# A change to a kernel

A Trainium2 kernel in raw Bass. Each change is traced through the code before it is run; then its result is given, and at the end why.

## The inputs

From the reference program:

~~~python
D_MODEL = 1024
BATCH = 1
SEQ = 256
DEPTH = 1
CHUNK = 64
D_MIX = D_MODEL
N_GROUPS = 4
GROUP_W = D_MIX // N_GROUPS
HEAD_DIM = 64
FOX_HEADS = GROUP_W // HEAD_DIM
FOX_DH = HEAD_DIM
Q_BLOCK = 128
FOX_BIAS_INIT = 2.0
GDN_HEADS = GROUP_W // HEAD_DIM
GDN_DK = HEAD_DIM
GDN_DV = HEAD_DIM
GDN_CONV = 4
HG_HEADS = GROUP_W // HEAD_DIM
HG_DK = HEAD_DIM
HG_DV = HEAD_DIM
HG_KW = HG_HEADS * HG_DK
GLA_HEADS = GROUP_W // HEAD_DIM
GLA_DV = HEAD_DIM
GLA_DK = HEAD_DIM // 2
GLA_KW = GLA_HEADS * GLA_DK
GLA_RANK = 16
GLA_NORM = 16.0
LA_BLOCK = 16
D_FF = ((8 * D_MODEL // 3 + 255) // 256) * 256
FFN_CONV = 3
EPS = 1e-6
IN_SIZES = (
    3 * GROUP_W, FOX_HEADS,
    3 * GROUP_W, GDN_HEADS, GDN_HEADS, GROUP_W,
    HG_KW, HG_KW, GROUP_W, GROUP_W,
    2 * GLA_KW, GROUP_W, GLA_RANK, GROUP_W,
)
IN_COLS = sum(IN_SIZES)
DEPTH_2 = 2
N_A_LAYERS = DEPTH_2 // 2
N_B_LAYERS = DEPTH_2 - N_A_LAYERS
CONV_WIDTH = 3
N_HEADS = 8
HEAD_DIM_2 = D_MODEL // (2 * N_HEADS)
def setup_inputs(seed=0):
    out = dict(first_inputs(seed))
    for name, value in second_inputs(seed + 1).items():
        if name != "x":
            out[name + "_2"] = value
    return out
def setup_inputs(seed=0):
    import zlib
    import numpy as np
    out = dict(_drawn_inputs(seed))
    spreads = {}
    factors = {'fox_b_f': 67.952, 'gla_b_gk': 3.324, 'ffn_conv_b': 2.87, 'g_pre_ple_2': 4.64}
    for name, (base, spread) in spreads.items():
        noise = np.random.default_rng([zlib.crc32(name.encode()), seed]).standard_normal(out[name].shape)
        drawn = base * np.exp(spread * noise) if base else spread * noise
        out[name] = jnp.asarray(drawn.astype(out[name].dtype))
    for name, factor in factors.items():
        out[name] = (out[name] * factor).astype(out[name].dtype)
    return out
~~~

## The kernel

This version passes the check below. Parts that the changes do not touch are left out, as marked.

~~~python
import math
from contextlib import ExitStack
import numpy as np
import concourse.bass as bass
from concourse import mybir
F = mybir.dt.float32
R = mybir.dt.float32r
I32 = mybir.dt.int32
ALU = mybir.AluOpType
ACT = mybir.ActivationFunctionType
AX = mybir.AxisListType.X
P = 128
TOK = 256
TT = TOK // P
D = 1024
KC = D // P
BLK = 2048
RING = 3
# ... lines 19 to 29 left out
STEP = {}
N_BLOCKS = 0
for _name, _n in (("mix_in", 15), ("mix_out", 4), ("ffn0", 3 * PAIRS), ("sc_in", 12), ("sc_out", 4),
                  ("ffn1", 3 * PAIRS), ("ple_proj0", 1), ("ple_gate0", 4), ("att", 12), ("att_out", 4), ("ffn2", 3 * PAIRS), ("ple_proj1", 1), ("ple_gate1", 4)):
    STEP[_name] = N_BLOCKS
# ... lines 35 to 44 left out
MASKS = ("e1", "e2", "e4", "e8", "e16", "e32", "e64", "after", "tri", "ones", "tri_again",
# ... lines 46 to 65 left out
T_PARTS = 5
# ... lines 67 to 71 left out
ONCE = {
# ... lines 73 to 75 left out
    "fox_by_act": ("fox_squares", "fox_rstd", "fox_copied"),
    "gdn_by_dve": ("gdn_sums", "gdn_normed"),
    "fox_by_dve": ("fox_sums", "fox_normed"),
    "decay_by_act": ("decay", "decay_t", "mt_ready"),
    "grams": ("decay_logs", "qk_gram", "decay_turned", "m_turned"),
    "bias_by_act": ("bias_rows", "lambda_exps"),
# ... lines 82 to 92 stand in the diff
BIAS_ROWS = 33
def build(nc, weights, small_in, x_in, masks_in, ident_in, channel_in, row_in, w_gk_in, p_in, table_in,
          onehot_in, last_gain_in, out):
    PER_KEY = N_HEADS * N_DIST
    bias_dram = nc.dram_tensor("bias_by_distance", (N_HEADS, N_DIST), F, kind="Internal").ap()
    bias_by_key = nc.dram_tensor("bias_by_key", (P, PER_KEY), F, kind="Internal").ap()
    with ExitStack() as ctx:
        sems = {}
        def sem(name):
            if name not in sems:
                sems[name] = ctx.enter_context(nc.semaphore(name))
            return sems[name]
# ... lines 105 to 122 left out
        ones_r = sb("ones", [P, P], R)
        ones = ones_r[:, :].bitcast(F)
# ... lines 125 to 209 left out
        PS = ctx.enter_context(nc.psum_tensor("PS", [P, 8, 512], F))
        sq4 = xn.rearrange("p t n -> p (t n)").rearrange("p (b n) -> p b n", b=4)
# ... lines 212 to 236 left out
        sum_y = place([P, 512])
# ... lines 238 to 269 left out
        def half_sign(name):
            at = ("even", "minus_even_plus_odd").index(name)
# ... lines 272 to 295 left out
        def rows_of_chunk(c):
            return slice(c * CHUNK, (c + 1) * CHUNK)
# ... lines 298 to 300 left out
        QUARTERS = [slice(HALF * q, HALF * (q + 1)) for q in range(4)]
# ... lines 302 to 314 left out
        hi_ready, lo_ready, block_used = sem("hi_ready"), sem("lo_ready"), sem("block_used")
        bank_summed, x_chunk = sem("bank_summed"), sem("x_chunk")
# ... lines 317 to 321 left out
        def bank_sum(u, i):
            return sum(SUMS_OF_ROW[:u]) + i
        def y_square(q, i):
            return sum(SQUARES_OF_POST[:q]) + i
        def y_sum(q, i=1):
            return sum(SUMS_OF_POST[:q]) + i
# ... lines 328 to 334 left out
        def _(sp):
            sp.dma_start(channel[:, 0:KC], channel_in[:, 0:KC]).then_inc(sem("gains_loaded"), 16)
            for b in range(4):
                sp.dma_start(x[:, 2 * b:2 * b + 2, :], x_in[:, 2 * b:2 * b + 2, :]).then_inc(sem(f"x_loaded{b}"), 16)
                quarter = slice(b * BLK // 4, (b + 1) * BLK // 4)
# ... lines 340 to 343 left out
            for half, done in enumerate((sem("half_loaded"), raw_loaded[2])):
                part = slice(half * BLK // 2, (half + 1) * BLK // 2)
                sp.dma_start(raw[:, 2, part], weights[1][:, part]).then_inc(done, 16)
# ... lines 347 to 351 left out
            def weights_in_pieces(n):
                sp.wait_ge(lo_ready, n - RING + 1)
                for piece in range(3):
                    rows = slice(32 * piece, 32 * piece + 32)
# ... lines 356 to 378 left out
            for b in range(4):
                t, half = divmod(b, 2)
                sp.wait_ge(x_chunk, 7 * KC + b + 1)
                sp.dma_start(out[t * P:(t + 1) * P, half * 512:(half + 1) * 512], by_quarter[:, b, :]).then_inc(sem("stored"), 16)
            sp.wait_ge(sem("stored"), 16 * 4)
        @block.gpsimd
        def _(pool):
            own, count = sem("pool_own"), [0]
            def link(ins):
                count[0] += 1
                ins.then_inc(own, 1)
                pool.wait_ge(own, count[0])
            pool.memset(eps[:, :], EPS).then_inc(once("eps_set")[0], 1)
            pool.memset(ones[:, :], 1.0).then_inc(once("ones_set")[0], 1)
            pool.memset(zeros_r[:, :].bitcast(F), 0.0).then_inc(once("zeros")[0], 1)
            pool.wait_ge(sem("mix_done"), 1)
            link(pool.memset(table, NEG))
# ... lines 396 to 411 left out
        def _(pe):
# ... lines 413 to 417 left out
            def columns(n0, slot, bank, operand, channel_major=True, middle=(), chunks=None):
                block_ready(n0)
                a_hi, a_lo = operand
                for f in range(2):
# ... lines 422 to 424 left out
                    for k in range(KC):
# ... lines 426 to 434 left out
                        else:
                            tok = slice(f * P, (f + 1) * P)
                            at = slice(k * 256, (k + 1) * 256)
# ... lines 438 to 442 left out
                last.then_inc(block_used, 1)
            def wide_columns(n0, slot, bank):
# ... lines 445 to 451 left out
                last.then_inc(block_used, 1)
            def add(o, lhs, rhs, start=False, stop=False):
                return pe.matmul(o, lhs, rhs, start=start, stop=stop, skip_group_check=True)
            def columns_by_chunk(p, n0, banks, operand):
                a_hi, a_lo = operand
                high, low = [(k, 0) for k in range(KC)], [(k, 1) for k in range(KC)]
                order = [chunk for pair in zip(high, low) for chunk in pair]
                if p in LED:
                    order = high[0:4] + low[0:1] + high[4:5] + low[1:4] + high[5:6] + low[4:6] + high[6:7] + low[6:7] + high[7:8] + low[7:8]
                for k, lo in order:
                    pe.wait_ge(lo_chunk if lo else hi_chunk, chunk_at(p, k))
                    for j, bank in enumerate(banks):
# ... lines 464 to 466 left out
                        for f in range(2):
                            at = k * 256 + f * P
                            o = PS[:, bank, f * TOK:(f + 1) * TOK]
                            if lo:
                                last = add(o, w_hi[:, slot, at:at + P], a_lo[:, k, :], False, k == KC - 1)
                                if k == KC - 1 and f == 1:
                                    last.then_inc(block_used, 1)
# ... lines 474 to 476 left out
            def columns_by_part(n0, bank, low_last, middle, chunks=None):
# ... lines 478 to 490 left out
                if low_last:
# ... lines 492 to 494 left out
                    part(w_hi, True, last=True).then_inc(block_used, 1)
                else:
# ... lines 497 to 499 left out
                    part(w_lo, False, last=True).then_inc(block_used, 1)
            def channel_rows(n0, slot, operand, k0, first, final, bank_of=lambda c: c // 2, signal=True, at_chunk=None,
                             order=range(KC), signals=(1, 3, 5)):
                block_ready(n0)
                a_hi, a_lo = operand
                for c in order:
                    if at_chunk:
                        at_chunk(c)
                    o = PS[:, bank_of(c), (c % 2) * TOK:(c % 2 + 1) * TOK]
                    for kk in range(2):
                        at = kk * D + c * P
                        ws_hi, ws_lo = w_hi[:, slot, at:at + P], w_lo[:, slot, at:at + P]
                        add(o, ws_hi, a_hi[:, k0 + kk, :], first and kk == 0 and c % 2 == 0)
                        add(o, ws_hi, a_lo[:, k0 + kk, :])
                        last = add(o, ws_lo, a_hi[:, k0 + kk, :], False, final and kk == 1)
                    if final and signal and c in signals:
# ... lines 516 to 521 stand in the diff
                channel_rows(n, n % RING, operand, k0, False, True, at_chunk=seven, order=SIX_FIRST, signals=(6, 1, 3, 5))
            def keep_busy(n, bank):
                for _ in range(n):
                    add(PS[:, bank, :], zeros_r[:, 0:P], zeros_r[:, :], True, True)
            def mean_of_x(p, bank, total, by_token=False):
                if p == 0:
                    pe.wait_ge(*once("zeros"))
                pe.wait_ge(sem("x_sum"), p + 1)
                last = add(PS[:, bank, 0:TOK], ones[:, :], total[:, 0:TOK], True, True)
                if by_token:
                    for t in range(TT):
                        last = add(PS[:, bank, TOK + 2 * t:TOK + 2 * t + 2], total[:, t * P:(t + 1) * P], ones[:, 0:2], False, True)
                last.then_inc(sem("x_ms"), 1)
            def mean_of_rounded(p, bank):
                pe.wait_ge(sem("x_sum"), p + 1)
                add(PS[:, bank, 0:TOK], ones_r[:, :], sum_hi[:, :], True)
                add(PS[:, bank, 0:TOK], ones_r[:, :], sum_lo[:, :], False, True).then_inc(sem("x_ms"), 1)
            def mean_of_y(q):
                o = PS[:, 7, 0:TOK]
                pe.wait_ge(sem("y_sum"), y_sum(q))
                if q in (1, 4):
# ... lines 543 to 552 stand in the diff
                o = PS[:, 7, 0:TOK]
                chunk = lambda c: sq4[:, c // 2, (c % 2) * TOK:(c % 2 + 1) * TOK]
                for c in range(KC):
                    if c < 6:
                        pe.wait_ge(sem("y_squares"), y_square(q, c // 2 + 1))
                    else:
                        pe.wait_ge(sem("last_y_squares"), c - 5)
                    last = add(o, ones[:, :], chunk(c), c == 0, c == KC - 1)
                last.then_inc(sem("y_ms"), 1)
            def last_layer(p, q):
                def token_major(slot, operand, k0, b, bank, first, final, high=True, low=True):
                    t, half = divmod(b, 2)
                    tok = slice(t * P, (t + 1) * P)
                    o = PS[:, bank, :]
                    for kk in range(2):
                        at = slice(kk * D + half * 512, kk * D + (half + 1) * 512)
                        hi, lo = (a[:, k0 + kk, tok] for a in operand)
# ... lines 570 to 575 left out
                n = STEP["ple_proj1"]
# ... lines 577 to 583 left out
                last.then_inc(block_used, 1)
                n = STEP["ple_gate1"]
                gate = lambda j, b: token_major((n + j) % RING, operand_of(p + 1), 2 * j, b, b, j == 0, j == 3)
                for j in range(2):
# ... lines 588 to 594 left out
                    last.then_inc(block_used, 1)
                def mean_by_token():
                    pe.wait_ge(sem("x_sum"), p + 2)
                    pe.wait_ge(sem("proj_copied"), 2)
                    for t in range(TT):
                        last = add(PS[:, 4, 2 * t:2 * t + 2], sum_x[:, t * P:(t + 1) * P], ones[:, 0:2], t == 0, True)
                    last.then_inc(sem("x_ms"), 1)
                def turn_x(b):
                    t, half = divmod(b, 2)
                    for c in range(4):
                        last = pe.transpose(PS[:, 4 + b, c * P:(c + 1) * P], x[:, 4 * half + c, t * P:(t + 1) * P], ident[:, :])
# ... lines 606 to 616 left out
                gate(3, 0).then_inc(bank_summed, 1)
                gate(3, 1).then_inc(bank_summed, 1)
# ... lines 619 to 624 left out
                gate(3, 2).then_inc(bank_summed, 1)
                gate(2, 3)
                gate(3, 3).then_inc(bank_summed, 1)
# ... lines 628 to 643 left out
            def first_columns():
                def small_products(k):
                    if k == 0:
                        block_ready(0)
                    at = slice(k * SMALL, (k + 1) * SMALL)
# ... lines 649 to 652 left out
                    if k == KC - 1:
                        last.then_inc(block_used, 1)
                for k in range(KC):
                    if k % 2 == 0 and k < 6:
                        pe.wait_ge(sem("quarter_lo"), k // 2 + 1)
                    for lo in range(2):
# ... lines 659 to 662 left out
                        for f in range(2):
                            at = slice(k * 256 + f * P, k * 256 + (f + 1) * P)
# ... lines 665 to 673 left out
                last.then_inc(block_used, 1)
# ... lines 675 to 687 left out
            def project(n, f, ks=range(KC)):
# ... lines 689 to 696 left out
                tok = slice(f * P, (f + 1) * P)
                for k in ks:
# ... lines 699 to 707 left out
                    else:
                        at = slice(k * 256, (k + 1) * 256)
# ... lines 710 to 713 left out
                if f == 1 and ks[-1] == KC - 1:
                    last.then_inc(block_used, 1)
# ... lines 716 to 782 left out
            def gdn_xcx(lv):
# ... lines 784 to 789 left out
                for u in range(8):
                    for even, odd in (QUARTERS[0:2], QUARTERS[2:4]):
                        mm(block_at(0, u, even), y_gd[odd, u, :], inv_t[odd, u, :])
                        last = mm(block_at(0, u, odd), ident[odd, odd], inv_t[odd, u, :])
# ... lines 794 to 809 left out
            def gdn_state_in(c):
                t, half = divmod(c, 2)
# ... lines 812 to 823 left out
            def gdn_state_out(c):
                t, half = divmod(c, 2)
# ... lines 826 to 1029 left out
            def ffn(f, p):
# ... lines 1031 to 1035 left out
                def triple(n, at, pairs_done, odd):
# ... lines 1037 to 1041 left out
                    channel_rows(n + 2, slot(at + 2), hid[odd], 0, False, False)
# ... lines 1043 to 1048 left out
                channel_rows(n0 + 6, slot(6), hid[0], 0, True, False)
# ... lines 1050 to 1053 left out
                channel_rows(n0 + 31, slot(31), hid[1], 0, False, False)
# ... lines 1055 to 1057 left out
                else:
                    channel_rows(n0 + 32, slot(32), hid[0], 0, False, True)
            ffn(0, 1)
            n0 = STEP["sc_in"]
# ... lines 1062 to 1083 left out
            for j in range(4):
                n = STEP["sc_out"] + j
# ... lines 1086 to 1090 left out
                if j < 3:
                    channel_rows(n, n % RING, (act_hi, act_lo), 2 * j, j == 0, False)
            last_rows(n, (act_hi, act_lo), 0)
            mean_of_y(0)
            def ffn_and_ple(layer, p, q):
# ... lines 1096 to 1105 left out
                n = STEP[f"ple_proj{layer}"]
                channel_rows(n, n % RING, (p_hi, p_lo), 0, True, True, lambda c: 4 + c // 2, False, mean_and_last_chunks)
# ... lines 1108 to 1110 left out
                for j in range(4):
                    n = STEP[f"ple_gate{layer}"] + j
                    pe.wait_ge(hi_chunk, chunk_at(p + 1, 2 * j + 1))
                    pe.wait_ge(lo_chunk, chunk_at(p + 1, 2 * j + 1))
                    channel_rows(n, n % RING, (h_hi, h_lo), 2 * j, j == 0, j == 3, at_chunk=y_read if j == 0 else None)
# ... lines 1116 to 1121 left out
            def logits(h):
# ... lines 1123 to 1125 left out
                for m in range(2):
                    r = slice(64 * m, 64 * m + 64)
# ... lines 1128 to 1160 left out
            n0 = STEP["att"]
# ... lines 1162 to 1190 left out
            for j, hook in enumerate((first_out, second_out, None, None)):
                n = STEP["att_out"] + j
# ... lines 1193 to 1195 left out
                if j < 3:
                    channel_rows(n, n % RING, (h_hi, h_lo), 2 * j, j == 0, False, at_chunk=hook)
# ... lines 1198 to 1201 left out
        def _(act):
            own, count = sem("act_own"), [0]
            def mark(ins):
                count[0] += 1
                ins.then_inc(own, 1)
            def link(ins):
                mark(ins)
                act.wait_ge(own, count[0])
            def split(n, slot, lap, steady=True):
                act.wait_ge(raw_loaded[slot], 16 * lap)
                if steady:
                    act.wait_ge(block_used, n - (RING - 1))
# ... lines 1214 to 1217 left out
            def prepare(p, splits_between=()):
                hi = operand_of(p)[0]
                for b in range(4):
# ... lines 1221 to 1224 left out
                    act.activation(sq4[:, b, :], flat(x[:, 2 * b:2 * b + 2, :]), ACT.Square).then_inc(sem("x_squares"), 1)
                    for n in splits_between[b:b + 1]:
                        ahead(n)
            def prepare_led(p):
# ... lines 1229 to 1232 left out
                def square(b, updates):
                    act.wait_ge(x_chunk, row + updates)
                    act.activation(sq4[:, b, :], flat(x[:, 2 * b:2 * b + 2, :]), ACT.Square).then_inc(sem("x_squares"), 1)
# ... lines 1236 to 1238 left out
                square(1, 4)
                square(0, 5)
                high(5, 6)
                square(2, 6)
                high(6, 7)
                high(7, 8)
                square(3, 8)
            def first_chunks():
                for b in range(4):
# ... lines 1248 to 1250 left out
                    quarter = slice(b * BLK // 4, (b + 1) * BLK // 4)
# ... lines 1252 to 1258 left out
                    act.activation(sq4[:, b, :], flat(x[:, 2 * b:2 * b + 2, :]), ACT.Square).then_inc(sem("x_squares"), 1)
# ... lines 1260 to 1263 left out
            def rstd_x(p, bank, dst, squared=None):
# ... lines 1265 to 1269 left out
                    mark(act.activation(part, PS[:, bank, at:at + n], ACT.Ln, scale=1.0 / D, bias=eps[:, :]))
                    at += n
                act.wait_ge(own, count[0])
                if squared is not None:
                    mark(act.activation(squared, dst, ACT.Exp, scale=-1.0))
                    act.wait_ge(own, count[0])
# ... lines 1276 to 1281 stand in the diff
                for b in range(3):
                    act.wait_ge(bank_summed, bank_sum(u, b + 2))
                    act.activation(sq4[:, b, :], PS[:, b, :], ACT.Square).then_inc(sem("y_squares"), 1)
                act.wait_ge(block_used, n_used)
                act.activation(sq4[:, 3, TOK:512], PS[:, 3, TOK:512], ACT.Square).then_inc(sem("y_squares"), 1)
            def first_operand(p, q):
                act.activation(first_x, x[:, 0, :], ACT.Identity, scale=ch(PREP[p]))
                act.activation(second_x, x[:, 1, :], ACT.Identity, scale=ch(PREP[p], 1))
                act.activation(first_gain, ch("post", KC * q), ACT.Identity, scale=ch(PREP[p]))
                act.activation(second_gain, ch("post", KC * q + 1), ACT.Identity, scale=ch(PREP[p], 1))
            def rstd_y(q):
                act.wait_ge(sem("y_ms"), q + 1)
                link(act.activation(r_y, PS[:, 7, 0:TOK], ACT.Ln, scale=1.0 / D, bias=eps[:, :]))
# ... lines 1295 to 1307 left out
            def tokens_from(n):
                act.wait_ge(block_used, n + 1)
# ... lines 1310 to 1321 left out
            def gates():
# ... lines 1323 to 1329 left out
                link(act.activation(gate_l, gate_z, ACT.Abs))
                link(act.activation(gate_l, gate_l, ACT.Exp, scale=-1.0))
# ... lines 1332 to 1334 left out
            def gate_exps():
# ... lines 1336 to 1338 left out
                for hh in range(2):
                    a = slice(64 * hh, 64 * hh + 64)
# ... lines 1341 to 1346 left out
            def log_sigmoid(dst, k):
                s = sq[:, (k - 1) * 512:(k - 1) * 512 + dst.shape[1] * dst.shape[2]].rearrange("p (t n) -> p t n", t=TT)
                link(act.activation(s, dst, ACT.Abs))
                link(act.activation(s, s, ACT.Exp, scale=-1.0))
# ... lines 1351 to 1363 left out
            def gdn_squares():
                act.wait_ge(sem("gdn_token_major"), 1)
                act.wait_ge(sem("gk_read"), 1)
                act.activation(sq, PS[:, 0:2, :].rearrange("p b n -> p (b n)"), ACT.Square).then_inc(once("gdn_squares")[0], 1)
            def rstd16(ready, done, scale, n=16):
                act.wait_ge(*once(ready))
                s = stat[:, 8:8 + n]
                link(act.activation(s, s, ACT.Ln, scale=scale, bias=eps[:, :]))
                act.activation(s, s, ACT.Exp, scale=-0.5).then_inc(once(done)[0], 1)
# ... lines 1373 to 1400 left out
            def heads_squares(k):
                if k == 0:
                    act.wait_ge(sem("group_out"), 2)
                    act.activation(sq.rearrange("p (t n) -> p t n", t=TT), xn[:, :, 0:2 * GROUP], ACT.Square) \
                        .then_inc(sem("group_squares"), 1)
                else:
                    act.wait_ge(sem("la_out"), 1)
                    act.activation(sq, PS[:, 6:8, :].rearrange("p b n -> p (b n)"), ACT.Square) \
                        .then_inc(sem("group_squares"), 1)
            def heads_rstd(k):
                act.wait_ge(sem("group_sums"), k + 1)
                s = stat[:, 8:24]
                link(act.activation(s, s, ACT.Ln, scale=1.0 / DH, bias=eps[:, :]))
# ... lines 1414 to 1420 left out
            def fox_squares():
                projected(act, "fox_q")
                projected(act, "fox_k")
                act.activation(sq.rearrange("p (t s n) -> p t s n", t=TT, s=2), tokm[:, :, 0:2, :], ACT.Square) \
# ... lines 1425 to 1550 left out
            def ffn(f, p):
                n0 = STEP[f"ffn{f}"]
# ... lines 1553 to 1555 left out
                def last_tap(dst, src, q, half, ready):
                    for c in range(2):
                        col = q * 2 + (half * FT + c)
# ... lines 1559 to 1562 left out
                def low_part(bank, n_used, copied):
                    act.wait_ge(block_used, n_used)
# ... lines 1565 to 1575 left out
                def hid_part(q, odd):
                    act.wait_ge(sem("hidden_ready"), q + (PAIRS * f + 1))
                    act.activation(hid[odd][0], hidden, ACT.Copy).then_inc(sem("hidden_hi"), 1)
                def triple(q, n_base, step, i, odd):
# ... lines 1580 to 1586 left out
                    hid_part(q, odd)
# ... lines 1588 to 1616 left out
            n0 = STEP["sc_in"]
            def low_part(bank, n_used, copied):
                act.wait_ge(block_used, n_used)
# ... lines 1620 to 1640 left out
                    ahead(n + 2)
                if i:
                    low_part(SC_BANKS[i][2], n + 3, WIDE + 3 * i)
                act.wait_ge(sem("sc_gated"), i + 1)
                act.activation(act_hi[:, 2 * i:2 * i + 2, :], hidden, ACT.Copy).then_inc(sem("sc_hi"), 1)
            for j in range(4):
# ... lines 1647 to 1653 stand in the diff
            def ffn_and_ple(layer, p, q):
                ffn(1 + layer, p)
                squares_of_y(p, q, STEP[f"ffn{1 + layer}"] + 3 * PAIRS)
                rstd_y(q)
                n = STEP[f"ple_gate{layer}"]
                prepare(p + 1, (n - 1, n))
                act.wait_ge(block_used, n)
# ... lines 1661 to 1691 left out
            def last_products(q):
                z = (s_gate, hidden, y_gate, y_up)
                def gate_sigmoid(b):
                    act.wait_ge(bank_summed, bank_sum(7, b + 1))
                    at = TOK + 2 * (b // 2)
                    act.activation(flat(z[b]), PS[:, b, :], ACT.Sigmoid, scale=r_x[:, at:at + 1]).then_inc(sem("gate_sigmoid"), 1)
                def square(b):
                    act.wait_ge(sem("ple_product"), 5 + b + 1)
                    act.activation(sq4[:, b, :], by_quarter[:, b, :], ACT.Square, accum_out=sum_of_squares[:, b:b + 1]) \
                        .then_inc(sem("y_squares"), 1)
                def rstd(t):
                    act.wait_ge(sem("y_squares"), y_square(q, 2 * t + 2))
                    act.wait_ge(sem("y_sum"), y_sum(q, t + 1))
                    r = norm_r[:, t:t + 1]
                    link(act.activation(r, sum_of_squares[:, 2 * t + 1:2 * t + 2], ACT.Ln, scale=1.0 / D, bias=norm_bias[:, t:t + 1]))
# ... lines 1707 to 1710 left out
                square(0)
                square(1)
                gate_sigmoid(2)
                square(2)
# ... lines 1715 to 1717 left out
                square(3)
                rstd(1)
            def product_squares(b):
                act.wait_ge(sem("ple_product"), b + 1)
                act.activation(sq4[:, b, :], flat(prod[:, 2 * b:2 * b + 2, :]), ACT.Square).then_inc(sem("y_squares"), 1)
            ffn_and_ple(0, 3, 1)
            prepare_led(5)
            a0 = STEP["att"]
# ... lines 1726 to 1742 left out
            def values(j):
                idx = ATT_ORDER.index(("v", j))
                act.wait_ge(block_used, a0 + idx + 1)
# ... lines 1746 to 1749 left out
            def head_squares(j):
                act.wait_ge(sem("heads_out"), j + 1)
                act.activation(head_sq[:, j % 2, 0, :], PS[:, (2, 2, 5, 4)[j], :], ACT.Square)
                act.activation(sq4[:, j, :], PS[:, (2, 2, 5, 4)[j], :], ACT.Square).then_inc(sem("head_squares"), 1)
            def head_rstd(j):
                act.wait_ge(sem("head_ms"), j + 1)
                s = sq4[:, j, :]
                link(act.activation(s, PS[:, (3, 3, 6, 7)[j], :], ACT.Ln, scale=1.0 / P, bias=eps[:, :]))
                act.activation(s, s, ACT.Exp, scale=-0.5).then_inc(sem("head_rstd"), 1)
            def head_hi(j):
                if j == 0:
                    act.wait_ge(block_used, a0 + 9)
# ... lines 1762 to 1804 left out
            ahead(a0 + 12)
            copy_weights(7)
            head_rstd(2)
            ahead(a0 + 13)
            head_hi(2)
            head_squares(3)
            head_rstd(3)
# ... lines 1812 to 1818 stand in the diff
            ffn_and_ple(1, 6, 4)
        @block.vector
        def _(dve):
            own, count = sem("dve_own"), [0]
            def mark(ins):
                count[0] += 1
                ins.then_inc(own, 1)
            def settle():
                dve.wait_ge(own, count[0])
            def link(ins):
                mark(ins)
                settle()
# ... lines 1831 to 1846 left out
            def sum_of_x(p, dst):
                dve.wait_ge(sem("x_squares"), 4 * p + 2)
                link(tt(dst, sq4[:, 0, :], sq4[:, 1, :], ALU.add))
                dve.wait_ge(sem("x_squares"), 4 * p + 3)
                link(tt(dst, dst, sq4[:, 2, :], ALU.add))
                dve.wait_ge(sem("x_squares"), 4 * p + 4)
                mark(tt(dst, dst, sq4[:, 3, :], ALU.add))
# ... lines 1854 to 1856 left out
            def fold_rounded(dst):
# ... lines 1858 to 1860 left out
                link(tt(near, near, far, ALU.add))
# ... lines 1862 to 1867 left out
            for b in range(4):
                quarter = slice(b * BLK // 4, (b + 1) * BLK // 4)
# ... lines 1870 to 1890 left out
            dve.wait_ge(block_used, 1)
            tt(small_t, PS[0:SMALL, 7, 0:TOK], r_1[0:SMALL, :], ALU.mult).then_inc(sem("proj_bank_read0"), 1)
            def sigmoid_rest(v):
                link(ts(v, v, 1.0, None, ALU.add))
# ... lines 1895 to 1924 left out
            def gk_logs():
# ... lines 1926 to 1928 left out
                link(stt(la[:, :, 2, :], la[:, :, 2, :], 0.0, s, ALU.min, ALU.subtract))
# ... lines 1930 to 1934 left out
            def gdn_scale(s, n):
                dve.wait_ge(block_used, n + 1)
# ... lines 1937 to 1949 left out
            def hg_queries():
                n = BLOCK_OF["hg_q"]
                dve.wait_ge(block_used, n + 1)
                tt(chm[:, 6:8, :], pair(bank_of_block(n)), units(r_1, 2), ALU.mult).then_inc(sem(f"proj_bank_read{n % 2}"), 1)
            def gla_queries_and_keys():
                n = BLOCK_OF["gla_qk"]
                dve.wait_ge(block_used, n + 1)
# ... lines 1957 to 1962 left out
            def gdn_norms():
                dve.wait_ge(*once("gdn_rstd"))
                link(ts(stat[:, 8:16], stat[:, 8:16], DH ** -0.5, None, ALU.mult))
# ... lines 1966 to 1992 left out
            def gdn_first_inverse():
# ... lines 1994 to 1998 left out
                link(tt(inv, units(block_mask("eye"), 8), inv, ALU.subtract))
                tt(inv, inv, inv_t, ALU.subtract).then_inc(sem("inv_ready"), 1)
            def gdn_first_turned():
# ... lines 2002 to 2009 left out
                link(tt(inv_t, units(block_mask("eye"), 8), inv_t, ALU.subtract))
# ... lines 2011 to 2014 left out
            def gdn_xcx(lv):
# ... lines 2016 to 2022 left out
                mark(ts(inv_full[:, :, 0:HALF], inv_t, half_sign("even"), None, ALU.mult))
# ... lines 2024 to 2029 left out
            def gdn_state_in(c):
                t, half = divmod(c, 2)
                r = slice(64 * half, 64 * half + 64)
# ... lines 2033 to 2035 left out
                for hh in range(2):
                    us = slice(t * 4 + hh, t * 4 + hh + 3, 2)
# ... lines 2038 to 2040 left out
            def gdn_state_out(c):
                t, half = divmod(c, 2)
                dve.wait_ge(sem("chunk_done"), c + 1)
                for r in range(2):
                    s = state[:, r, :]
                    ins = stt(s, s, e_last[:, t, half, r:r + 1], PS[:, 2, r * DH:(r + 1) * DH], ALU.mult, ALU.add)
# ... lines 2047 to 2052 left out
            def fox_and_gdn_norm():
# ... lines 2054 to 2056 left out
                link(tt(v, v, s, ALU.mult))
# ... lines 2058 to 2140 left out
            def la_all():
                three = lambda v, b: v.rearrange("p (m two n) -> p m two n", two=2, n=b)
# ... lines 2143 to 2147 left out
                def operand(lv):
# ... lines 2149 to 2152 left out
                    w, z = three(w_lv[:, lv % 4, :], b), three(z_lv[:, lv % 2, :], b)
                    if lv >= 2:
                        dve.wait_ge(sem("pairs"), lv)
                    mark(tt(z[:, :, 0, :], w[:, :, 0, :], three(k3, b)[:, :, 0, :], ALU.mult))
                    tt(z[:, :, 1, :], w[:, :, 1, :], three(q3, b)[:, :, 1, :], ALU.mult).then_inc(sem("level_operand"), 1)
# ... lines 2158 to 2169 left out
                operand(0)
                for lv in range(8):
                    if lv < 7:
                        operand(lv + 1)
# ... lines 2174 to 2187 left out
            def half_lo(n, half):
                dve.wait_ge(hi_ready, n + 1)
                part = slice(half * BLK // 2, (half + 1) * BLK // 2)
                ins = tt(w_lo[:, n % RING, part], raw[:, n % RING, part], w_hi[:, n % RING, part].bitcast(F), ALU.subtract)
                if half:
# ... lines 2193 to 2262 left out
            def chunk_done(u, c, n_used):
                if c < 6:
                    dve.wait_ge(bank_summed, bank_sum(u, c // 2 + 1))
                else:
                    dve.wait_ge(block_used, n_used)
            def add_residual(u, n_used):
                def update(c):
                    chunk_done(u, c, n_used)
# ... lines 2271 to 2277 left out
                ahead(n_used - 1)
# ... lines 2279 to 2287 left out
            def add_post(u, q, y, banks_first=False, between=None):
                scaled, done = sem("y_scaled"), [T_PARTS * q]
                dve.wait_ge(sem("y_rstd"), q + 1)
                def scale(b, half=None):
                    if half is None:
                        tt(y_scaled[b], y(b), units(r_y, 2), ALU.mult).then_inc(scaled, 1)
                    else:
                        tt(y_scaled[b][:, half, :], y(b)[:, half, :], r_y, ALU.mult).then_inc(scaled, 1)
# ... lines 2296 to 2343 left out
            def led_chunks(u, q, y, scale, update):
# ... lines 2345 to 2374 left out
                scale(3)
                lo(4)
                update(6)
                lo(5)
                update(7)
                lo(6)
# ... lines 2381 to 2395 stand in the diff
                link(tt(total, total, sq4[:, 3, 0:TOK], ALU.add))
                dve.wait_ge(sem("y_squares"), y_square(q, 4))
                link(tt(bank_2, sq4[:, 2, 0:TOK], sq4[:, 2, TOK:512], ALU.add))
                link(tt(total, total, bank_2, ALU.add))
                dve.wait_ge(sem("y_squares"), y_square(q, 5))
                tt(total, total, sq4[:, 3, TOK:512], ALU.add).then_inc(done, 1)
            add_residual(0, STEP["mix_out"] + 4)
# ... lines 2403 to 2411 left out
            def ffn(f, p):
                n0 = STEP[f"ffn{f}"]
# ... lines 2414 to 2416 left out
                def read(z, bank, done, q, n_used):
                    dve.wait_ge(block_used, n_used)
                    tt(z, pair(bank), units(r_x[:, 0:TOK], 2), ALU.mult).then_inc(done, 1)
                    dve.wait_ge(done, q + (PAIRS * f + 1))
                def read_wide(z, bank, done, q, n_used, copied):
                    dve.wait_ge(block_used, n_used)
# ... lines 2423 to 2425 left out
                    tt(z, z, units(r_x[:, 0:TOK], 2), ALU.mult).then_inc(done, 1)
                    dve.wait_ge(done, q + (PAIRS * f + 1))
# ... lines 2428 to 2438 left out
                def hid_part(q, odd):
                    dve.wait_ge(sem("hidden_hi"), q + (PAIRS * f + 1))
                    tt(hid[odd][1], hidden, hid[odd][0].bitcast(F), ALU.subtract).then_inc(sem("hidden_split"), 1)
                def triple(q, n_base, step, i, odd):
# ... lines 2443 to 2449 left out
                    hid_part(q, odd)
# ... lines 2451 to 2482 left out
            add_residual(1, STEP["ffn0"] + 3 * PAIRS)
            n0 = STEP["sc_in"]
            def add_parts(z, bank, n_used, copied):
                dve.wait_ge(block_used, n_used)
# ... lines 2487 to 2489 left out
            for i in range(4):
                n = n0 + 3 * i
                ahead(n)
                if i == 0:
# ... lines 2494 to 2496 left out
                    dve.wait_ge(block_used, n + 1)
                    tt(s_gate, pair(SC_BANKS[0][0]), units(r_x2, 2), ALU.mult).then_inc(sem("sc_gc"), 1)
                    dve.wait_ge(sem("sc_gc"), 1)
                    dve.wait_ge(block_used, n + 2)
# ... lines 2501 to 2518 left out
                dve.wait_ge(block_used, n + 3)
                if i == 0:
                    link(tt(z_gate, pair(SC_BANKS[0][2]), units(r_x[:, 0:TOK], 2), ALU.mult))
                else:
                    add_parts(z_gate, SC_BANKS[i][2], n + 3, WIDE + 3 * i)
                    link(tt(z_gate, z_gate, units(r_x[:, 0:TOK], 2), ALU.mult))
# ... lines 2525 to 2528 left out
            for j in range(4):
                ahead(STEP["sc_out"] + j)
            sum_of_y(0)
            add_post(2, 0, pair)
            def ffn_and_ple(layer, p, q):
                ffn(1 + layer, p)
                n = STEP[f"ple_gate{layer}"]
# ... lines 2536 to 2546 left out
                def read(b, half=None):
                    c = 2 * b + 1 if half is None else 2 * b + half
                    chunk_done(row, c, n + 4)
                    if half is None:
                        ins = tt(z[b], pair(b), units(r_x[:, 0:TOK], 2), ALU.mult)
                    else:
                        ins = tt(z[b][:, half, :], pair(b)[:, half, :], r_x[:, 0:TOK], ALU.mult)
                    ins.then_inc(sem("ple_z"), 1)
                def product(b, half=None):
                    dve.wait_ge(sem("gate_sigmoid"), 5 * layer + (b + 1 if half is None else b + half + 1))
                    if half is None:
                        ins = tt(prod[:, 2 * b:2 * b + 2, :], z[b], pair(4 + b), ALU.mult)
                    else:
                        ins = tt(prod[:, 6 + half, :], z[b][:, half, :], proj_67[:, half * TOK:(half + 1) * TOK], ALU.mult)
# ... lines 2561 to 2565 left out
                def last_square(half):
                    dve.wait_ge(sem("ple_product"), 4 + half)
                    v = prod[:, 6 + half, :]
                    tt(sq4[:, 3, half * TOK:(half + 1) * TOK], v, v, ALU.mult).then_inc(sem("last_y_squares"), 1)
                slot = (n + 5) % RING
                dve.wait_ge(raw_loaded[slot], 16 * ((n + 5) // RING + 1))
                dve.wait_ge(block_used, n + 5 - (RING - 1))
# ... lines 2573 to 2587 left out
            def last_products(z, q):
# ... lines 2589 to 2595 left out
                def bias(t):
                    dve.wait_ge(sem("y_squares"), y_square(q, 2 * t + 1))
                    ts(norm_bias[:, t:t + 1], sum_of_squares[:, 2 * t:2 * t + 1], 1.0 / D, EPS, ALU.mult, ALU.add) \
                        .then_inc(sem("y_sum"), 1)
# ... lines 2600 to 2621 left out
            ahead(STEP["att"])
# ... lines 2623 to 2627 left out
            def lambda_sums():
                lv4 = rows("lambda", 256).rearrange("p (a b d) -> p a b d", a=2, b=2)
                lj = lg1[0].rearrange("p a n -> p (a n)")[:, 0:P].rearrange("p (a d) -> p a d", a=2)
                link(tt(lj, lv4[:, :, 0, :], lv4[:, :, 1, :], ALU.mult))
                dve.tensor_reduce(lam[:, 0:2], lj, AX, ALU.add).then_inc(sem("lambda_sums"), 1)
            def lambda_minus():
                dve.wait_ge(*once("lambda_exps"))
                link(tt(lam[:, 2:3], lam[:, 1:2], lam[:, 0:1], ALU.subtract))
                link(ts(lam[:, 3:4], lam[:, 2:3], -LAMBDA_INIT, None, ALU.add))
            a0 = STEP["att"]
            def keys(j):
                idx = ATT_ORDER.index(("k", j))
                dve.wait_ge(block_used, a0 + idx + 1)
                tt(k_t[:, 2 * j:2 * j + 2, :], pair(ATT_BANK[idx]), units(r_x[:, 0:TOK], 2), ALU.mult).then_inc(sem("kq_read"), 1)
            def queries(j):
                idx = ATT_ORDER.index(("q", j))
                dve.wait_ge(block_used, a0 + idx + 1)
# ... lines 2645 to 2673 left out
            def head_norm(j):
                dve.wait_ge(sem("head_rstd"), j + 1)
                stt(q_t[:, 2 * j:2 * j + 2, :], pair((2, 2, 5, 4)[j]), 1.0 - LAMBDA_INIT,
                    sq4[:, j, :].rearrange("p (c n) -> p c n", c=2), ALU.mult, ALU.mult).then_inc(sem("heads_normed"), 1)
# ... lines 2678 to 2853 left out
~~~

## The check

Each version is built for the chip and then run in the instruction-level simulator with its race detector on. The run must end, and the outputs must be finite and agree with the reference within bounds. A version can fail by a data race, a semaphore race, a deadlock, NaN or inf, wrong values, a read of memory that it has not written, or a refusal by the build. The simulator fills memory that was never written with NaN and refuses most reads of bytes that still belong to an earlier tile. The race detector takes semaphore waits and drains, with what follows from them, as order. Queue order serves between TensorE's matmuls and transposes, except in the row-tile case below; on another engine it does not order a compute instruction's write after an earlier compute instruction's read, whatever the distance. It also counts as data races, when nothing orders them, two engines on one PSUM bank and 32-partition quadrant, reads included; two matmuls from different row tiles of one tiling mode into one bank and quadrant; and two Pool instructions in which different Q7 cores both read or both write the same 16 partitions, the cores being counted from each operand's start partition. A wait on an engine's compute instruction covers its earlier compute instructions. Most reads of SBUF or PSUM bytes last written under another tensor's name are refused, padding included.

## Change 1, to the kernel above

~~~diff
--- before.py
+++ after.py
@@ -82,11 +82,12 @@
     "bias_by_pe": ("bias_by_head",),
     "constants": ("eps_set", "ones_set", "zeros"),
 }
-SUMS_OF_ROW = [3, 3, 4, 4, 3, 4, 4, 4]
+SUMS_OF_ROW = [3, 3, 6, 4, 3, 6, 4, 4]
 LED = (3, 5, 6)
+FIRST_OF_BANK = (6, 4, 2, 0, 1, 3, 5, 7)
 SIX_FIRST = (6, 0, 1, 2, 3, 4, 5, 7)
-SQUARES_OF_POST = [5, 5, 3, 5, 5, 5]
-SUMS_OF_POST = [2, 1, 0, 2, 1, 2]
+SQUARES_OF_POST = [7, 5, 3, 7, 5, 5]
+SUMS_OF_POST = [1, 1, 0, 1, 1, 2]
 N_HEADS = 8
 LAMBDA_INIT = 0.8 - 0.6 * math.exp(-0.3)
 N_DIST = 384
@@ -516,6 +517,12 @@
                         last.then_inc(bank_summed, 1)
                 last.then_inc(block_used, 1)
             def last_rows(n, operand, q, k0=6):
+                if q in (0, 3):
+                    def three(c):
+                        if c == 3:
+                            pe.wait_ge(sem("y_squares"), y_square(q, 3))
+                    channel_rows(n, n % RING, operand, k0, False, True, at_chunk=three, order=FIRST_OF_BANK, signals=(6, 4, 2, 1, 3, 5))
+                    return
                 def seven(c):
                     if c == 7:
                         pe.wait_ge(sem("y_squares"), y_square(q, 1))
@@ -543,10 +550,10 @@
                     add(o, ones[:, :], sum_y[:, 0:TOK], True, True).then_inc(sem("y_ms"), 1)
                     return
                 add(o, ones[:, :], sum_y[:, 0:TOK], True)
-                pe.wait_ge(sem("y_squares"), y_square(q, 5))
-                add(o, ones[:, :], sq4[:, 3, TOK:512])
-                pe.wait_ge(sem("y_sum"), y_sum(q, 2))
-                add(o, ones[:, :], sum_y[:, TOK:512], False, True).then_inc(sem("y_ms"), 1)
+                pe.wait_ge(sem("y_squares"), y_square(q, 6))
+                add(o, ones[:, :], sq4[:, 2, TOK:512])
+                pe.wait_ge(sem("y_squares"), y_square(q, 7))
+                add(o, ones[:, :], sq4[:, 3, TOK:512], False, True).then_inc(sem("y_ms"), 1)
                 keep_busy(8, 4)
             def mean_of_products(q):
                 pe.wait_ge(sem("x_rstd"), 5)
@@ -1276,6 +1283,21 @@
                 for part in parts:
                     ins = act.activation(part, part, ACT.Exp, scale=-0.5)
                 ins.then_inc(sem("x_rstd"), 1)
+            def squares_by_chunk(u, q, n_used):
+                def square(i, b, at):
+                    if i < 7:
+                        act.wait_ge(bank_summed, bank_sum(u, i))
+                    else:
+                        act.wait_ge(block_used, n_used)
+                    act.activation(sq4[:, b, at], PS[:, b, at], ACT.Square).then_inc(sem("y_squares"), 1)
+                even, odd = slice(0, TOK), slice(TOK, 512)
+                square(1, 3, even)
+                square(2, 2, even)
+                square(3, 1, even)
+                square(4, 0, slice(0, 512))
+                square(5, 1, odd)
+                square(6, 2, odd)
+                square(7, 3, odd)
             def squares_of_y(u, q, n_used):
                 act.wait_ge(bank_summed, bank_sum(u, 1))
                 act.activation(sq4[:, 3, 0:TOK], PS[:, 3, 0:TOK], ACT.Square).then_inc(sem("y_squares"), 1)
@@ -1647,7 +1669,7 @@
                 ahead(STEP["sc_out"] + j)
             act.wait_ge(*once("bias_by_head"))
             act.activation(bias_row, PS[0:N_HEADS, 5, 0:N_DIST], ACT.Copy).then_inc(once("bias_rows")[0], 1)
-            squares_of_y(2, 0, STEP["sc_out"] + 4)
+            squares_by_chunk(2, 0, STEP["sc_out"] + 4)
             first_operand(3, 0)
             rstd_y(0)
             prepare_led(3)
@@ -1812,7 +1834,7 @@
             head_hi(3)
             ahead(a0 + 14)
             ahead(a0 + 15)
-            squares_of_y(5, 3, STEP["att_out"] + 4)
+            squares_by_chunk(5, 3, STEP["att_out"] + 4)
             first_operand(6, 3)
             rstd_y(3)
             prepare_led(6)
@@ -2381,15 +2403,18 @@
                 lo(7)
             def sum_of_y(q):
                 done = sem("y_sum")
+                total, bank_2 = sum_y[:, 0:TOK], sum_y[:, TOK:512]
                 if q in (0, 3):
+                    bank_0 = bank_2
                     dve.wait_ge(sem("y_squares"), y_square(q, 3))
-                    link(tt(sum_y, sq4[:, 0, :], sq4[:, 1, :], ALU.add))
-                    link(tt(sum_y[:, 0:TOK], sum_y[:, 0:TOK], sum_y[:, TOK:512], ALU.add))
-                    tt(sum_y[:, 0:TOK], sum_y[:, 0:TOK], sq4[:, 3, 0:TOK], ALU.add).then_inc(done, 1)
+                    mark(tt(total, sq4[:, 3, 0:TOK], sq4[:, 2, 0:TOK], ALU.add))
                     dve.wait_ge(sem("y_squares"), y_square(q, 4))
-                    tt(sum_y[:, TOK:512], sq4[:, 2, 0:TOK], sq4[:, 2, TOK:512], ALU.add).then_inc(done, 1)
+                    link(tt(bank_0, sq4[:, 0, 0:TOK], sq4[:, 0, TOK:512], ALU.add))
+                    link(tt(total, total, sq4[:, 1, 0:TOK], ALU.add))
+                    link(tt(total, total, bank_0, ALU.add))
+                    dve.wait_ge(sem("y_squares"), y_square(q, 5))
+                    tt(total, total, sq4[:, 1, TOK:512], ALU.add).then_inc(done, 1)
                     return
-                total, bank_2 = sum_y[:, 0:TOK], sum_y[:, TOK:512]
                 dve.wait_ge(sem("y_squares"), y_square(q, 3))
                 link(tt(sum_y, sq4[:, 0, :], sq4[:, 1, :], ALU.add))
                 link(tt(total, total, bank_2, ALU.add))
~~~

### Trace

1. Hunks in order.
 - Constants: `SUMS_OF_ROW` rows 2 and 5 go 4→6. `FIRST_OF_BANK` is new. `SQUARES_OF_POST` posts 0 and 3 go 5→7, and `SUMS_OF_POST` posts 0 and 3 go 2→1.
 - `last_rows`: for q 0 and 3 a new order, a new hook `three` and six signals (banks 0-3, `bank_summed`, `y_squares`).
 - `mean_of_y`: the last two matmuls read `sq4[:, 2, TOK:512]` and `sq4[:, 3, TOK:512]`, writing bank 7.
 - `squares_by_chunk`: new on ScalarE, seven squares from banks 0-3 into `sq4`.
 - Two ScalarE call sites move to it.
 - `sum_of_y`: a new chain over `sum_y`, with one increment of `y_sum`.

2. Do the signal counts match? `channel_rows` runs c = 6,4,2,0,1,3,5,7 with `final` True. It increments `bank_summed` when c is in (6,4,2,1,3,5), which is six times: `bank_sum(u,1)` is chunk 6, 2 is chunk 4, 3 is chunk 2, 4 is chunk 1, 5 is chunk 3 and 6 is chunk 5. For u=2 the base is 3+3=6, so values 7 to 12. Row 3 then starts from 12, row 5 from 12+4+3=19 with values 20 to 25, and row 7 from 29. Every printed wait goes through `bank_sum`, so later rows move along. Chunk 7 is last and outside `signals`, so its final matmul carries only `block_used`. The six matches the constant.

3. Does each square read finished chunks? Chunk c lies in bank c//2, half c%2. Square 1 reads bank 3 even, chunk 6. Square 2 reads bank 2 even, chunk 4. Square 3 reads bank 1 even, chunk 2. Square 4 reads all of bank 0 after the signal of chunk 1. Chunk 0 has no signal, but it precedes chunk 1, and the Trainium skill's TensorE page states that matmuls complete in program order. Squares 5 and 6 read chunks 3 and 5. Square 7 waits `block_used >= n_used`, with n_used `STEP["sc_out"] + 4`, the end of that block. Each read has its own chunk behind it.

4. Can TensorE write a bank that ScalarE is reading? The Trainium skill's PSUM page makes any two engines in one bank and quadrant a collision.
 - While chunks 4, 2, 0 and 1 are written (banks 2, 1, 0, 0), squares 1-3 can be running. Square 1 is on bank 3, which is not written until chunk 7. Square 2 starts after chunk 4 completes, and bank 2 is next written by chunk 5. Square 3 starts after chunk 2, and bank 1 is next written by chunk 3.
 - Chunk 3 is preceded by `pe.wait_ge(sem("y_squares"), y_square(q, 3))`, so squares 1-3 are complete before chunks 3, 5 and 7.
 - Square 4 is on bank 0, which gets nothing more. Squares 5 and 6 run beside chunks 5 and 7: square 5 on bank 1 against writes to banks 2 and 3, square 6 on bank 2 against bank 3. The single wait covers all three reopened banks.

5. Can that wait deadlock? TensorE stalls at chunk 3 for three ScalarE squares. These need chunks 6, 4 and 2, all issued before the stall. ScalarE reaches them after `ahead(STEP["sc_out"] + 3)` and the wait on `bias_by_head`. The removed path had TensorE stop at chunk 7 for `y_square(q, 1)`, which needed the same ScalarE prefix, so the prefix must complete without anything from after TensorE's block n start beyond chunk 6. No circle forms. In the att case the prefix ends with `ahead(a0 + 15)`.

6. Are the accumulation flags still right? `first` is False for this block, so the new order issues no start flag and clears no `has_written` bits. Starting happened in block j=0, in the unchanged default order.

7. Square counts: posts 0 and 3 now give seven increments from `squares_by_chunk`. Bases become 0, 7, 12, 15, 22, 27. Post 1 still does one, three and one squares in `squares_of_y`, and its unchanged branch waits indices 3, 4 and 5. Post 2's three come from `product_squares`. All increments come from ScalarE, in one queue, so a threshold names one instruction and no competing increment arises.

8. `sum_of_y` for q=0. After squares 1-3: `mark(tt(total, sq4[:, 3, 0:TOK], sq4[:, 2, 0:TOK]))`. After square 4: `link(tt(bank_0, ...))`, which waits the count of both instructions. Then `link` adds `sq4[:, 1, 0:TOK]`, `link` adds `bank_0`, and after square 5 the last adds `sq4[:, 1, TOK:512]` and increments `y_sum`. Is the unsettled first write read early? The link on the second waits `own` to the total count, which covers it. `total` and `bank_0` are disjoint halves of `sum_y`. Each later read and write follows a settled link.

9. Does the mean cover everything once? VectorE's total holds chunks 6, 4, 0, 1, 2 and 3. TensorE adds `sq4[:, 2, TOK:512]` (chunk 5, after index 6) and `sq4[:, 3, TOK:512]` (chunk 7, after index 7). That is eight chunks, none doubled. The operands are the same fp32 buffer that the older matmul took, and `stop` with `y_ms` sits on the last.

10. `y_sum` thresholds: post 0 is 1, post 1 is 2, post 3 is 3, post 4 is 4, post 5 is 5 and 6. `sum_of_y` increments once for posts 0, 1, 3 and 4; the two `bias(t)` increments serve post 5. The passing table for post 1 already had 1. Names in the shared branch: `total, bank_2` is moved above the `if`, so q=1 still finds both.

11. Reuse of `sq4` and `sum_y`. Could a moved write hit an earlier reader? ScalarE's first write into `sq4` still follows the signal of chunk 6 in the last block; the others are later still. For q=3, `head_norm(j)` reads `sq4[:, j, :]` on VectorE, but the att_out products depend on those normalised heads, and the last block follows them. VectorE's write into `sum_y` still follows three squares within the same block. After the mean, `rstd_y` waits `y_ms`, which follows TensorE's reads and, through `y_sum`, every VectorE read, before `prepare_led` overwrites `sq4`.

12. Lines 2296-2343 and others are left out and may use these counters; nothing printed uses a stale index. The printed `add_post` begins behind `y_rstd`.

13. Forecast: no fault is found. The riskiest new access is TensorE reopening banks 1, 2 and 3 after ScalarE reads of their even halves; `pe.wait_ge(sem("y_squares"), y_square(q, 3))` at c == 3 closes it. The version should pass.

Verdict before the run: it passes the check (chance of passing: 90 in 100).

### Result

The version passed the check. It also gave the right result on a Trainium2 chip.

## Why change 1 passed

A near version failed with a data race:

~~~text
PsumBankConflict: PSUM bank conflict (core 0): Activation READ(PS) and the earlier PE WRITE(PS) both use PSUM bank 2, partitions 0-31, and nothing orders them: the earlier instruction is PE instruction #3788 and engine Activation is only synchronized with PE instructions through #3782.
Prior Instruction I-3605 :  PE Matmult out=[dt.float32@PS_set+1280:[[4096, 128], [1, 256]]] in=[dt.float32r@act_hi_52_set+1792:[[2048, 128], [1, 256]], dt.float32r@w_lo_set+3712:[[6144, 128], [1, 128]]] start_tensor_calc=False stop_tensor_calc=True tile_size=(128, 128) tile_position=(0, 0)  update:S[bank_summed]++1
[cut]
~~~

From that version to this one (the hunks that bear on the fault; 4 others are left out):

~~~diff
--- before.py
+++ after.py
@@ -83,9 +83,10 @@
     "constants": ("eps_set", "ones_set", "zeros"),
 }
-SUMS_OF_ROW = [3, 3, 5, 4, 3, 5, 4, 4]
+SUMS_OF_ROW = [3, 3, 6, 4, 3, 6, 4, 4]
 LED = (3, 5, 6)
+FIRST_OF_BANK = (6, 4, 2, 0, 1, 3, 5, 7)
 SIX_FIRST = (6, 0, 1, 2, 3, 4, 5, 7)
-SQUARES_OF_POST = [6, 5, 3, 6, 5, 5]
-SUMS_OF_POST = [2, 1, 0, 2, 1, 2]
+SQUARES_OF_POST = [7, 5, 3, 7, 5, 5]
+SUMS_OF_POST = [1, 1, 0, 1, 1, 2]
 N_HEADS = 8
 LAMBDA_INIT = 0.8 - 0.6 * math.exp(-0.3)
@@ -517,9 +518,14 @@
                 last.then_inc(block_used, 1)
             def last_rows(n, operand, q, k0=6):
+                if q in (0, 3):
+                    def three(c):
+                        if c == 3:
+                            pe.wait_ge(sem("y_squares"), y_square(q, 3))
+                    channel_rows(n, n % RING, operand, k0, False, True, at_chunk=three, order=FIRST_OF_BANK, signals=(6, 4, 2, 1, 3, 5))
+                    return
                 def seven(c):
                     if c == 7:
                         pe.wait_ge(sem("y_squares"), y_square(q, 1))
-                channel_rows(n, n % RING, operand, k0, False, True, at_chunk=seven, order=SIX_FIRST,
-                             signals=(6, 1, 3, 4, 5) if q in (0, 3) else (6, 1, 3, 5))
+                channel_rows(n, n % RING, operand, k0, False, True, at_chunk=seven, order=SIX_FIRST, signals=(6, 1, 3, 5))
             def keep_busy(n, bank):
                 for _ in range(n):
@@ -1278,14 +1284,25 @@
                     ins = act.activation(part, part, ACT.Exp, scale=-0.5)
                 ins.then_inc(sem("x_rstd"), 1)
+            def squares_by_chunk(u, q, n_used):
+                def square(i, b, at):
+                    if i < 7:
+                        act.wait_ge(bank_summed, bank_sum(u, i))
+                    else:
+                        act.wait_ge(block_used, n_used)
+                    act.activation(sq4[:, b, at], PS[:, b, at], ACT.Square).then_inc(sem("y_squares"), 1)
+                even, odd = slice(0, TOK), slice(TOK, 512)
+                square(1, 3, even)
+                square(2, 2, even)
+                square(3, 1, even)
+                square(4, 0, slice(0, 512))
+                square(5, 1, odd)
+                square(6, 2, odd)
+                square(7, 3, odd)
             def squares_of_y(u, q, n_used):
                 act.wait_ge(bank_summed, bank_sum(u, 1))
                 act.activation(sq4[:, 3, 0:TOK], PS[:, 3, 0:TOK], ACT.Square).then_inc(sem("y_squares"), 1)
-                for b in range(2 if q in (0, 3) else 3):
+                for b in range(3):
                     act.wait_ge(bank_summed, bank_sum(u, b + 2))
                     act.activation(sq4[:, b, :], PS[:, b, :], ACT.Square).then_inc(sem("y_squares"), 1)
-                for half in range(2 if q in (0, 3) else 0):
-                    act.wait_ge(bank_summed, bank_sum(u, half + 4))
-                    at = slice(half * TOK, (half + 1) * TOK)
-                    act.activation(sq4[:, 2, at], PS[:, 2, at], ACT.Square).then_inc(sem("y_squares"), 1)
                 act.wait_ge(block_used, n_used)
                 act.activation(sq4[:, 3, TOK:512], PS[:, 3, TOK:512], ACT.Square).then_inc(sem("y_squares"), 1)
~~~

The change squares a PSUM bank's even half before its odd half is summed. The easiest break is TensorE reopening a bank ScalarE is still reading. `FIRST_OF_BANK` writes chunks 6, 4, 2, 0, 1, 3, 5, 7. Chunks 3, 5 and 7 reopen banks 1, 2 and 3, whose even halves are squares 3, 2 and 1. Before chunk 3, `pe.wait_ge(sem("y_squares"), y_square(q, 3))` holds TensorE until those three reads finish. Bank 0 is read whole after chunk 1 and not written again in this block.

The near version used `SIX_FIRST` with signals `(6, 1, 3, 4, 5)`. It squared bank 2's even half on chunk 4's signal while chunk 5 went straight into the same bank; its only wait was at `c == 7`. The message fits: `PS_set+1280` is 1024 + 256, bank 2's odd half, chunk 5. Instruction #3788 lies six matmuls (one chunk) after #3782, through which Activation was synchronized. The ScalarE instruction is not printed; it is likely that even-half square.

The deciding rule is in the message and in the Trainium skill's PSUM page: two engines in one bank and quadrant collide, reads included and disjoint columns too. On that page the near version would be at risk on a chip as well (not run).

The trace in hindsight. The forecast was right. Step 4 decided it: it takes each reopened bank and closes it with the one `y_square(q, 3)` wait. Step 5 infers too much: the old stall stood at chunk 7, with chunks 3 and 5 already issued, so its pass did not by itself show that the ScalarE prefix needs neither of them. Recounted: `bank_sum` gives 7 to 12 for row 2 and 20 to 25 for row 5; the square bases are 0, 7, 12, 15, 22, 27; the `y_sum` thresholds are 1, 2, 3, 4, 5 and 6.

Step 5's deadlock argument leaned on the passing version's wait needing the same ScalarE prefix, and step 11's on heads feeding the output products; both partly rest on left-out lines. Step 12 set aside left-out lines that may use these counters. The pass settles those doubts for the simulator, and the right result on the chip shows no harm there.

To carry over. When a change makes another engine read half of a PSUM bank earlier, find the next TensorE write into the bank's other half and check that a wait on that read stands before it, since disjoint columns do not separate them.
